# A change to a kernel

A Trainium2 kernel in raw Bass. Each change is traced through the code before it is run; then its result is given, and at the end why.

## The inputs

From the reference program:

~~~python
D_MODEL = 1024
BATCH = 1
SEQ = 512
DEPTH = 1
D_MIX = D_MODEL
D_ATTN = D_MIX // 2
D_LRU = D_MIX - D_ATTN
HEAD_DIM = 64
N_ATTN_HEADS = D_ATTN // HEAD_DIM
N_LRU_BLOCKS = 8
LRU_BLOCK = D_LRU // N_LRU_BLOCKS
CONV_WIDTH = 4
LRU_C = 8.0
Q_BLOCK = 128
N_GROUPS = 4
EXPERTS_PER_GROUP = 4
N_EXPERTS = N_GROUPS * EXPERTS_PER_GROUP
TOP_K_IN_GROUP = 2
D_EXPERT = D_MODEL // 2
LN_EPS = 1e-5
RMS_EPS = 1e-6
NEG_INF = -1e30
DEEPNORM_ALPHA = (2.0 * DEPTH) ** 0.25
DEEPNORM_BETA = (8.0 * DEPTH) ** -0.25
D_IN = 3 * D_ATTN + N_ATTN_HEADS + 2 * D_LRU
_first_inputs = first_inputs
_narrow_inputs = first_inputs
GRID_W = 64
CTX_LEN = 256
NA_HEADS = 8
NA_WIN_R = 8
NA_WIN_C = 16
GQA_HEADS = 8
GQA_KV_HEADS = 2
ROPE_THETA = 10000.0
N_EXPERTS_2 = 32
TOP_K = 4
D_FF = D_MODEL
SWIGLU_LIMIT = 7.0
SWIGLU_ALPHA = 1.702
EXPERT_BLOCK = 128
NORM_EPS = 1e-6
NA_WIDTH = NA_HEADS * HEAD_DIM
GQA_WIDTH = GQA_HEADS * HEAD_DIM
GQA_KV_WIDTH = GQA_KV_HEADS * HEAD_DIM
def setup_inputs(seed=0):
    out = dict(first_inputs(seed))
    for name, value in second_inputs(seed + 1).items():
        if name != "x":
            out[name + "_2"] = value
    return out
def setup_inputs(seed=0):
    import zlib
    import numpy as np
    out = dict(_drawn_inputs(seed))
    spreads = {}
    factors = {'ctx_2': 6.953,
     'c_ctx_2': 2.818,
     'b_mod_2': 8.0,
     'g_pre_mix_2': 8.0,
     'g_post_mix_2': 8.0,
     'g_pre_ffn_2': 8.0,
     'g_post_ffn_2': 28.038,
     'rpb_2': 51.382,
     'g_qnorm_2': 8.0,
     'g_knorm_2': 8.0,
     'b_router_2': 47.466,
     'b_gu_2': 43.319,
     'b_dn_2': 64.0}
    for name, (base, spread) in spreads.items():
        noise = np.random.default_rng([zlib.crc32(name.encode()), seed]).standard_normal(out[name].shape)
        drawn = base * np.exp(spread * noise) if base else spread * noise
        out[name] = __import__('jax').numpy.asarray(drawn.astype(out[name].dtype))
    for name, factor in factors.items():
        out[name] = (out[name] * factor).astype(out[name].dtype)
    return out
~~~

## The kernel

This version passes the check below. Parts that the changes do not touch are left out, as marked.

~~~python
from collections import namedtuple
from contextlib import ExitStack, contextmanager
import concourse.bass as bass
from concourse import mybir
F32 = mybir.dt.float32
F32R = mybir.dt.float32r
I32 = mybir.dt.int32
U32 = mybir.dt.uint32
ALU = mybir.AluOpType
ACT = mybir.ActivationFunctionType
AX = mybir.AxisListType
P = 128
D = 1024
KD = D // P
T = 512
TT = T // P
# ... lines 17 to 21 left out
ALPHA = 2.0 ** 0.25
NEG = -1e30
SLOTS = 6
HI_SLOTS = 3
AHEAD = 2
CHUNK = 2048
# ... lines 28 to 33 stand in the diff
    return eng.matmul(out, a[1], b[0], start=False, stop=stop)
def chain(eng, sem):
    count = [0]
    def link(ins):
        count[0] += 1
        ins.then_inc(sem, 1)
        eng.wait_ge(sem, count[0])
# ... lines 41 to 43 left out
    before = nc.snapshot_sems()
# ... lines 45 to 50 left out
def sems(nc, ctx, prefix, *names):
    return namedtuple("Semaphores", names)(*[nc.alloc_semaphore(name=f"{prefix}_{n}") for n in names])
def stream_sems(nc, ctx, prefix, k, used=None, after=None, offset=0, more_hi=(), slots=SLOTS):
    s = Parts()
    s.hi_made = nc.alloc_semaphore(name=f"{prefix}_hi_made")
    s.lo_made = nc.alloc_semaphore(name=f"{prefix}_lo_made")
    s.chunk_used = used if used is not None else nc.alloc_semaphore(name=(f"{prefix}_chunk_used"))
    s.after, s.offset, s.ahead, s.ahead_landed = after, offset, 0, ()
# ... lines 59 to 61 left out
    s.landed = [nc.alloc_semaphore(name=(f"{prefix}_landed{i}")) for i in range(slots)]
# ... lines 63 to 65 left out
def load_chunk(sp, k, s, src, c, per=0, j=0):
    slots = len(s.raw)
    if per or c >= slots:
        sp.wait_ge(s.chunk_used, used_by(s, c - slots, per, j))
# ... lines 70 to 72 left out
    sp.dma_start(dst, src).then_inc(s.landed[c % slots], 16)
def load_ahead(nc, k, block, name, srcs):
    if not srcs:
        return
    here = nc.alloc_semaphore(name=f"{name}_ahead")
# ... lines 78 to 82 left out
def landed(eng, s, c, per=0, j=0):
    slots = len(s.raw)
# ... lines 85 to 90 left out
    eng.wait_ge(s.landed[c % slots], (per // slots) * 16 * j + 16 * (c // slots + 1))
def make_hi(act, k, s, c, per=0, j=0, whole=False):
    landed(act, s, c, per, j)
    if whole:
        act.wait_ge(s.hi_made, per * j + c)
        act.sem_inc(s.hi_made, 1)
# ... lines 97 to 100 left out
def make_lo(dve, k, s, c, per=0, j=0, whole=False):
    dve.wait_ge(s.hi_made, per * j + c + 1)
    if whole:
        dve.wait_ge(s.lo_made, per * j + c)
        dve.sem_inc(s.lo_made, 1)
# ... lines 106 to 108 left out
def chunk_halves(pe, k, s, c, width, per=0, j=0):
# ... lines 110 to 116 left out
    rows = [("conv_w", a["conv_w"].rearrange("o w (j p) -> (o w j) p", p=P)),
            ("conv_b", a["conv_b"].rearrange("o (j p) -> (o j) p", p=P)),
            ("b_rg", a["b_rg"].rearrange("o (j p) -> (o j) p", p=P)),
            ("b_ig", a["b_ig"].rearrange("o (j p) -> (o j) p", p=P)),
            ("lam", a["lru_lambda"].rearrange("o (j p) -> (o j) p", p=P)),
            ("g_lru", a["g_lru"].rearrange("o (j p) -> (o j) p", p=P)),
# ... lines 123 to 139 left out
class Modulation:
    def __init__(self, nc, name, jobs, acc, pairs, slots, early):
        self.jobs, self.acc, self.pairs, self.slots = jobs, acc, pairs, slots
        self.s = sems(nc, None, name, "acc", "summed", "reduced", "chain", "put", "rows_turned", "rows_made")
        self.landed = [nc.alloc_semaphore(name=f"{name}_landed{i}") for i in range(len(slots))]
# ... lines 145 to 148 left out
        self.place = [c % len(slots) if c < first else early + (c - first) % (len(slots) - early) for c in range(total)]
    def use(self, c):
        return self.place[:c].count(self.place[c])
    def ready(self, u):
        return [i for i in range(len(self.jobs)) if u >= 0 and u * MOD_PER <= KD * i + KD - 1 < (u + 1) * MOD_PER]
    def load(self, pool, c):
        slot, n = self.place[c], self.use(c)
        if n:
            pool.wait_ge(self.s.acc, [b for b in range(c) if self.place[b] == slot][-1] + 1)
        _, w, _, piece = self.jobs[c // KD][0:4]
        src = w[0, c % KD * P:(c % KD + 1) * P, piece * D:(piece + 1) * D]
        pool.dma_start(self.slots[slot], src).then_inc(self.landed[slot], 16)
    def accumulate(self, k, dve, u):
        for c in range(u * MOD_PER, min((u + 1) * MOD_PER, len(self.place))):
            i, kd = c // KD, c % KD
            acc, chunk, cond = self.acc[i % NACC], self.slots[self.place[c]], self.jobs[i][0]
            scale = k.silu[:, KD * cond + kd:KD * cond + kd + 1]
            dve.wait_ge(self.landed[self.place[c]], 16 * (self.use(c) + 1))
# ... lines 167 to 183 left out
    def put(self, k, dve, jobs):
        for i in jobs:
            _, _, block, piece, kind, target, gain, _ = self.jobs[i]
            at = block * NBIAS + piece * KD
            bias, total = k.bias_cols[:, at:at + KD], k.small[:, 96 + KD * (i % 2):96 + KD * (i % 2) + KD]
            pair = k.psum[:, self.pairs[i % 2]:self.pairs[i % 2] + 2, :].rearrange("p b (m n) -> p (b m) n", n=P)
            dve.wait_ge(self.s.summed, i + 1)
            dve.tensor_reduce(total, pair, AX.X, ALU.add).then_inc(self.s.reduced, 1)
            dve.wait_ge(self.s.reduced, i + 1)
            if kind == "plain":
                dve.tensor_tensor(target, total, bias, ALU.add).then_inc(self.s.put, 1)
                continue
            ins = dve.scalar_tensor_tensor(out=target, in0=total, scalar=1.0, in1=bias, op0=ALU.add, op1=ALU.add)
            if kind == "gain":
                ins.then_inc(self.s.chain, 1)
                dve.wait_ge(self.s.chain, sum(job[4] == "gain" for job in self.jobs[:i + 1]))
# ... lines 200 to 205 left out
    def copy_rows(self, k, act):
        n = len(self.jobs)
        act.wait_ge(self.s.rows_turned, 1)
        act.activation(k.arena[0:n * KD, ROWS_AT:ROWS_AT + P], k.psum[0:n * KD, 6, 0:P], ACT.Copy).then_inc(self.s.rows_made, 1)
    def store_rows(self, k, sp):
        sp.wait_ge(self.s.rows_made, 1)
        for i, job in enumerate(self.jobs):
            k.mod_stores += 1
            sp.dma_start(job[7].rearrange("o (k p) -> (o k) p", p=P),
                         k.arena[i * KD:(i + 1) * KD, ROWS_AT:ROWS_AT + P]).then_inc(k.mod_stored, 16)
ZEROS_AT = 24596
def first_in(nc, k, a, xn, u, chunks, whole, ada, acc, later, held):
    rows, nrows = column_rows(a)
    outs = [(n, use, i) for n, ch in enumerate(chunks) for use in ch["uses"]
            for i in range(TT if use["kind"] == "T" else 2)]
    after = [sum(o[0] <= n for o in outs) for n in range(len(chunks))]
# ... lines 222 to 230 left out
    PAIRS, TURN = (2, 4), (6, 7, 2, 3, 4, 5, 6, 7)
    with stage(nc) as ctx:
# ... lines 233 to 370 left out
        def _(act):
# ... lines 372 to 381 left out
            for i in range(KD):
# ... lines 383 to 385 left out
                act.activation(whole[i % 2], k.psum[:, TURN[i], :], ACT.Identity, bias=k.mod["sh1"][:, i:i + 1],
                               scale=k.mod["sc1"][:, i:i + 1]).then_inc(s.whole, 1)
# ... lines 388 to 403 left out
        def _(dve):
            link = chain(dve, s.chain)
            def accumulate(i, kd):
                c, kk = NQ * i + kd // 2, kd % 2
                chunk = ada[c].rearrange("p (k n) -> p k n", k=2)[:, kk, :]
                scale = k.silu[:, kd:kd + 1]
# ... lines 410 to 419 left out
            def put(i, name, extra):
                pair = k.psum[:, PAIRS[i]:PAIRS[i] + 2, :].rearrange("p b (m n) -> p (b m) n", n=P)
# ... lines 422 to 474 left out
def normalise(nc, k, name, src, ntt, width, dst, centre, eps, gain=None, bias=None, store=None, gate=None):
    halves = width // 512
    with stage(nc) as ctx:
        s = sems(nc, ctx, name, "rows", "chain", "ready", "root", "done", "stored")
# ... lines 479 to 549 left out
def column_chunk(w, first, width=256):
# ... lines 551 to 747 left out
def attend(nc, k, name, spec, probs, turned, make, first=(), ahead=()):
# ... lines 749 to 774 left out
    logits = k.psum[:, 0:4, :].rearrange("p (b a) n -> p b (a n)", b=2)
    with stage(nc) as ctx:
# ... lines 777 to 887 left out
        def _(dve):
# ... lines 889 to 891 left out
            def find_max(u):
                h, t = u // TILES, u % TILES
                dve.wait_ge(s.scored, u + 1)
                if spec.bias is not None:
                    part, bias = spec.bias(logits[:, u % 2, :], h, t)
# ... lines 897 to 907 left out
            def scale(u):
# ... lines 909 to 945 left out
    spec.splits, spec.bias, spec.late = False, None, {}
# ... lines 947 to 958 left out
        rows = slice(HD * (h % 2), HD * (h % 2) + HD)
# ... lines 960 to 1049 left out
def block_one_mixer(nc, k, a):
    w_1, w_2 = a["w_ada"], a["w_mod_2"]
    g_ffn = col(k, "g_ffn", 0, KD)
    mod, gate = k.mod, k.gate_rows
# ... lines 1054 to 1059 left out
    arena = k.arena
    def beside_in(nc):
        acc = [k.rows[:, 0, :], k.rows[:, 1, :], k.pair[:].rearrange("p a n -> p (a n)"), arena[:, 23060:23060 + D]]
        slots = [arena[:, c:c + D] for c in (16384, 17408, 0, 1024, 2048, 3072)]
# ... lines 1064 to 1110 left out
    branches.whole = [x[:, j, :] for x in (o, lru) for j in range(4)]
# ... lines 1112 to 1115 left out
    branches.columns = (k.mod_turned, k.mod_columns.rearrange("c (j p) -> (c j) p", p=P))
    spare = k.ring[:, 0:2, :].rearrange("p a (b n) -> p (a b) n", n=D)
    u = k.ring[:, 2:4, :].rearrange("p a (b n) -> p (a b) n", n=T)
    rows = [k.rows[:, 0, :]] + [k.ring[:, 4 + i // 2, D * (i % 2):D * (i % 2) + D] for i in range(4)]
# ... lines 1120 to 1133 left out
def project_and_normalise(nc, k, name, first, mixed, weights, tmp, upper, lower, last, rows, routers, xn, u):
    W = sum(ws.shape[1] for ws, _ in routers)
    router, bias = router_weights(k, W), router_bias(k, W)
# ... lines 1137 to 1144 left out
    with stage(nc) as ctx:
        s = sems(nc, ctx, name, "rows", "router", "last", "w_hi", "w_lo", "multiplied", "emptied", "chain", "squared1", "inverted1",
                 "rooted1", "mixed", "squared2", "inverted2", "rooted2", "done", "turned", "put", "scored", "stored", "m_hi", "m_lo", "b_squared", "b_summed",
                 "meant1", "meant2", "columns", "summed", "b_inverted", "b_rooted", "half", "part")
# ... lines 1149 to 1240 left out
        def _(act):
            def square(t, src, out, total, done):
                act.activation(out, src, ACT.Square, accum_out=total[:, t:t + 1]).then_inc(done, 1)
            def root(t, inv, out, ready, done):
# ... lines 1245 to 1250 left out
            def branch_in(t):
# ... lines 1252 to 1254 left out
                act.activation(tmp[:, t % 2, :], x_rows(k.psum[:, 0:2, :]), ACT.Copy,
                               scale=branch_root[:, 2 * t:2 * t + 1]).then_inc(s.part, 1)
            def spread(t, meant, minus, out, total, done):
                act.wait_ge(meant, t + 1)
# ... lines 1259 to 1276 left out
            if first:
                for kk in range(KD):
                    if kk % 2 == 0:
                        act.activation(hi[kk // 2], raw[kk // 2], ACT.Copy).then_inc(s.w_hi, 1)
                    act.activation(mixed[0][kk], first.whole[kk], ACT.Copy, scale=first.gain[kk]).then_inc(s.m_hi, 1)
                for part, squares in zip(first.parts, first.squares):
                    act.activation(squares, part, ACT.Square).then_inc(s.b_squared, 1)
# ... lines 1284 to 1331 left out
        def _(dve):
            link = chain(dve, s.chain)
            def invert(t, src, scale, eps, inv, ready):
                link(dve.tensor_scalar(inv[:, t:t + 1], src, scale, eps, ALU.mult, ALU.add))
                dve.reciprocal(inv[:, t:t + 1], inv[:, t:t + 1]).then_inc(ready, 1)
            def mean(t, total, minus, meant):
                dve.tensor_scalar(minus[:, t:t + 1], total[:, t:t + 1], -1.0 / D, None, ALU.mult).then_inc(meant, 1)
# ... lines 1339 to 1344 left out
            def mix_in(t):
                x, part = k.x[:, t, :], tmp[:, t % 2, :]
                if first:
                    gate = rows[0][0]
# ... lines 1349 to 1381 left out
            def take_out(t):
                x, out, scale, shift = k.x[:, t, :], xn[:, t, :], rows[3 - (not first)][0], rows[4 - (not first)][0]
# ... lines 1384 to 1433 left out
def route(nc, k, name, experts, top, groups, m):
    E, G = experts, groups
    W = E + G
    R = k.route
    NI = R.max_items + 1
# ... lines 1439 to 1448 stand in the diff
            for x in shape:
                n *= x
            ap = k.arena[:, ROUTE_AT + at[0]:ROUTE_AT + at[0] + n]
            at[0] += n
            if len(shape) == 1:
                return ap
            letters = "abcd"[:len(shape)]
            return ap.rearrange(f"p ({' '.join(letters)}) -> p {' '.join(letters)}",
                                **{x: y for x, y in zip(letters, shape)})
        bias, logits = router_bias(k, W), take(TT, W)
        scores, cand = take(TT, E), take(TT, E)
        best, first, chosen = take(TT, top), take(TT), take(top, TT, E)
        total, shifted, picked = take(TT), take(TT, top), take(TT + 1, E)
        below = take(P)
# ... lines 1463 to 1482 stand in the diff
                for half in range(2):
                    sp.dma_start(k.rows[32 * half:32 * half + m.experts].rearrange("p a d -> p (a d)"), b_up
                                 ).then_inc(R.bias_landed, 16)
            sp.wait_ge(s.items, 1)
# ... lines 1487 to 1499 stand in the diff
                for r in range(1, top):
# ... lines 1501 to 1506 stand in the diff
            pe.matmul(k.psum[:, 1, 0:(TT + 1) * E], k.before[:], picked.rearrange("p t e -> p (t e)"), start=True, stop=False)
            for t in range(TT):
                ins = pe.matmul(k.psum[:, 1, (t + 1) * E:(TT + 1) * E], k.ones[:], wide(picked[:, t, :], 1, TT - t),
                                start=False, stop=t == TT - 1)
# ... lines 1511 to 1517 stand in the diff
        def _(act):
            if G:
                act.wait_ge(s.gexp_in, 1)
# ... lines 1521 to 1524 left out
        def _(dve):
            link = chain(dve, s.chain)
# ... lines 1527 to 1538 left out
            dve.sem_inc(s.logits, 1)
# ... lines 1540 to 1565 left out
            dve.sem_inc(s.chosen, 1)
            dve.tensor_tensor(shifted, best, wide(best[:, :, 0], 2, top), ALU.subtract).then_inc(s.wexp_in, 1)
# ... lines 1568 to 1573 left out
            dve.sem_inc(s.weighed, 1)
            dve.wait_ge(s.ranked, 1)
# ... lines 1576 to 1584 left out
            link(dve.tensor_reduce(R.expert_f[:, 0:NI], cmp, AX.X, ALU.add))
            link(dve.tensor_scalar(R.expert_f[:, 0:NI], R.expert_f[:, 0:NI], E - 1.0, None, ALU.min))
            link(dve.tensor_copy(R.expert_i[:, 0:NI], R.expert_f[:, 0:NI]))
            dve.sem_inc(s.items, 1)
# ... lines 1589 to 1592 left out
            for r in range(top):
                link(dve.tensor_tensor(cand, chosen[:, r], pos, ALU.mult))
                link(dve.tensor_reduce(posf[:, :, r], cand, AX.X, ALU.add))
            link(dve.tensor_copy(pos_i.bitcast(I32), posf))
# ... lines 1597 to 1622 stand in the diff
    w, first = part
    rows = w[bass.ds(e, 1)].rearrange(m.row_view, p=P)
    per = CHUNK // m.width
# ... lines 1626 to 1632 stand in the diff
    KPC = CHUNK // m.width
    BANKS = m.width // 512
    nA = nC = KD // KPC
# ... lines 1636 to 1642 stand in the diff
        at[0] += n
        return (k.arena_r if rounded else k.arena)[0:rows, at[0] - n:at[0]]
    def tiles(n, rounded=False):
        return take(n * P, rounded).rearrange("p (k n) -> p k n", k=n)
    xg = take(D)
    xw = [tiles(KD) for _ in range(2)] if WHOLE else None
    x_hi, x_lo = [tiles(KD, True) for _ in range(2)], [tiles(KD, True) for _ in range(2)]
    h = take(m.width)
    gate, sig, prod = (take(m.width) for _ in range(3))
    h_hi, h_lo = tiles(FK, True), tiles(FK, True)
    ysb = take(D).rearrange("p (h n) -> p h n", h=2)
    idx, to_row = take(1).bitcast(I32), take(1).bitcast(I32)
# ... lines 1655 to 1668 left out
    with stage(nc) as ctx:
        s = sems(nc, ctx, name, "idx", "to_row", "settled", "gathered", "x_turned", "x_whole", "x_hi", "x_lo", "part_read",
# ... lines 1671 to 1676 left out
        PAIRS = (R.max_items - 1) // 2
        @block.sync
        def _(sp):
            def up(e, part, c0, per, j):
# ... lines 1681 to 1683 left out
            def down(e, c0, per, j):
# ... lines 1685 to 1693 left out
            if biased:
                for t in range(TT):
                    sp.wait_ge(s.y_made, t + 1)
                    sp.dma_start(m.y[t * P:(t + 1) * P, :], first_y[t]).then_inc(R.y_ready, 16)
            with sp.Fori(0, PAIRS) as i:
                for p in (1, 2):
                    j = 2 * i + p
                    with sp.If(j < n):
                        e = expert(j)
                        up(e, m.gate, -nB, PER, j)
                        down(expert(j - 1), nA - nB, PER, j)
                        up(e, m.up, nA, PER, j)
            down(expert(n - 1), -nB, PER, n)
            then.sync(sp)
        @block.gpsimd
        def _(pool):
            n = pool.value_load(R.last[0:1, 0:1], min_val=0, max_val=R.max_items - 1) + 1
            def gather(j, first=False):
                if not first:
                    pool.wait_ge(s.gathered, 16 * j)
                pool.tensor_copy(idx, R.ids[:, bass.ds(j, 1)]).then_inc(s.idx, 1)
                pool.wait_ge(s.idx, j + 1)
# ... lines 1716 to 1737 stand in the diff
                    with pool.If(j < n):
                        gather(j + 1)
                        scatter(j - 1)
            scatter(n - 1)
            pool.wait_ge(s.y_stored, 16 * n + 16)
            pool.sem_inc(s.finished, 1)
        @block.tensor
        def _(pe):
            n = pe.value_load(R.last[0:1, 0:1], min_val=0, max_val=R.max_items - 1) + 1
            def turn_x(j, first=False):
                pe.wait_ge(s.gathered, 16 * j + 16)
# ... lines 1749 to 1762 left out
            def up(p, half, c0, per, j, before=None):
# ... lines 1764 to 1785 left out
            def down(j, c0, per, jj):
                pe.wait_ge(s.h_lo, jj)
                for q in range(nB):
                    w = chunk_halves(pe, k, ss, c0 + q, D, per, jj)
                    if q == 0:
                        pe.wait_ge(s.y_put, j + 1)
# ... lines 1792 to 1820 left out
            pe.wait_ge(s.gathered, 32)
# ... lines 1822 to 1842 left out
        def _(act):
# ... lines 1844 to 1853 left out
            def sigmoid(j, free=True):
                if m.swiglu:
# ... lines 1856 to 1858 left out
                    act.activation(sig, gate, ACT.Sigmoid, scale=1.702).then_inc(s.sig, 1)
# ... lines 1860 to 1864 left out
                act.wait_ge(s.h_turned, j + 1)
                part, banks = turned_banks(h_hi, FK)
                act.activation(part, banks, ACT.Copy).then_inc(s.h_hi, 1)
# ... lines 1868 to 1874 stand in the diff
            make_hi(act, k, ss, 0)
            if biased:
                for t in range(TT):
# ... lines 1878 to 1882 left out
            for c in range(nA + nC):
                if c >= 2:
                    make_hi(act, k, ss, c, whole=c in WHOLE)
                if c == nA - 1:
                    read_x(1, 1)
                if c == nA + 1:
                    if not m.swiglu:
                        act.wait_ge(ss.chunk_used, FIRST + nA)
                    sigmoid(0, False)
            with act.Fori(0, PAIRS) as i:
                for p in (1, 2):
                    j = 2 * i + p
                    with act.If(j < n):
                        for l in range(PER):
# ... lines 1897 to 1900 left out
                            if l == nA + 2:
                                if not m.swiglu:
                                    act.wait_ge(ss.chunk_used, PER * j + (FIRST - nB + nA))
                                sigmoid(j)
                        act.wait_ge(ss.chunk_used, PER * j + (FIRST + nA))
# ... lines 1906 to 1915 left out
        def _(dve):
            n = dve.value_load(R.last[0:1, 0:1], min_val=0, max_val=R.max_items - 1) + 1
            def select(dst, j, sem):
                dve.tensor_scalar(dst[0:64, :], wide(k.half_row[:, 0], 1, P), R.expert_f[0:64, bass.ds(j, 1)], None,
                                  ALU.is_equal).then_inc(sem, 1)
# ... lines 1921 to 1930 left out
            def clip_gate(j, used):
                dve.wait_ge(ss.chunk_used, used + FIRST)
                dve.tensor_scalar(gate, up_banks(0), 7.0, None, ALU.min).then_inc(s.part_read, 1)
            def glu_gate(j):
                dve.wait_ge(s.sig, j + 1)
                dve.tensor_tensor(gate, gate, sig, ALU.mult).then_inc(s.scaled, 1)
# ... lines 1937 to 1946 left out
            def silu_up(j, used):
# ... lines 1948 to 1951 left out
                dve.sem_inc(s.h_part, 1)
            dve.sem_inc(ss.chunk_used, FIRST)
# ... lines 1954 to 1980 left out
            if biased:
                dve.wait_ge(R.y_ready, 16 * TT)
            with dve.Fori(0, PAIRS) as i:
                for p in (1, 2):
                    j = 2 * i + p
                    with dve.If(j < n):
# ... lines 1987 to 2003 left out
                        if biased:
                            select(sel_up[(p + 1) % 2], j + 1, s.sel_up)
                        lo_x(j + 1, (p + 1) % 2)
            if m.swiglu:
# ... lines 2008 to 2011 left out
            lo_h(n - 1)
            for q in range(1, nB):
                make_lo(dve, k, ss, -nB + q, PER, n)
# ... lines 2015 to 2032 stand in the diff
        sp.wait_ge(finished, 1)
        rows_of(0)
        rows_of(1)
        rows_of(2)
        rows_of(3)
        for i, src in enumerate(ahead):
# ... lines 2039 to 2044 stand in the diff
        def square(t):
            act.wait_ge(s.normed, t + 1)
            act.activation(xn[:, t, :], k.x[:, t, :], ACT.Square, accum_out=squares[:, t:t + 1]).then_inc(s.squared, 1)
        def apply(t):
            act.wait_ge(s.ready2, t + 1)
            act.activation(rstd2[:, t:t + 1], inv2[:, t:t + 1], ACT.Sqrt).then_inc(s.root2, 1)
            act.wait_ge(s.root2, t + 1)
# ... lines 2052 to 2062 stand in the diff
        square(1)
        apply(0)
        spread(3)
        root(2)
        square(2)
        apply(1)
        root(3)
        square(3)
        apply(2)
        apply(3)
# ... lines 2073 to 2084 stand in the diff
            x = k.x[:, t, :]
            dve.wait_ge(s.spread, t + 1)
            link(dve.tensor_scalar(inv[:, t:t + 1], spreads[:, t:t + 1], 1.0 / D, 1e-5, ALU.mult, ALU.add))
            dve.reciprocal(inv[:, t:t + 1], inv[:, t:t + 1]).then_inc(s.ready, 1)
            if t == 0:
                dve.wait_ge(s.affine, 32)
            link(dve.scalar_tensor_tensor(out=x, in0=x, scalar=minus[:, t:t + 1], in1=gain, op0=ALU.add, op1=ALU.mult))
            dve.wait_ge(s.root, t + 1)
            dve.scalar_tensor_tensor(out=x, in0=x, scalar=rstd[:, t:t + 1], in1=bias, op0=ALU.mult,
                                     op1=ALU.add).then_inc(s.normed, 1)
        def mean(t):
            dve.wait_ge(s.squared, t + 1)
# ... lines 2097 to 2113 left out
def combine_and_store(nc, k, y, gain_dram, gate_dram, out, finished):
    R = k.route
    total = k.arena[:, 4096:4096 + TT * D].rearrange("p (t d) -> p t d", t=TT)
    squared = k.arena[:, 8192:8192 + TT * D].rearrange("p (t d) -> p t d", t=TT)
    gain, gate = k.rows[:, 0, :], k.rows[:, 1, :]
    inv, rstd, squares = (k.small[:, 4 * i:4 * i + TT] for i in range(3))
    s = sems(nc, None, "cs", "rows", "chain", "squared", "ready", "root", "done", "stored")
    landed_y = [nc.alloc_semaphore(name=f"cs_y{i}") for i in range(TT)]
    HALF = D // 2
    def sync(sp):
        sp.dma_start(gain, gain_dram.partition_broadcast(P)).then_inc(s.rows, 16)
        sp.dma_start(gate, gate_dram.partition_broadcast(P)).then_inc(s.rows, 16)
        sp.wait_ge(finished, 1)
        for t in range(TT):
            sp.dma_start(total[:, t, :], y[t * P:(t + 1) * P, :]).then_inc(landed_y[t], 16)
# ... lines 2129 to 2134 left out
    def scalar(act):
        def square(t):
            act.wait_ge(landed_y[t], 16)
            act.activation(squared[:, t, :], total[:, t, :], ACT.Square, accum_out=squares[:, t:t + 1]).then_inc(s.squared, 1)
        def root(t):
            act.wait_ge(s.ready, t + 1)
            act.activation(rstd[:, t:t + 1], inv[:, t:t + 1], ACT.Sqrt).then_inc(s.root, 1)
# ... lines 2142 to 2149 left out
    def vector(dve):
        link = chain(dve, s.chain)
        def mean(t):
            dve.wait_ge(s.squared, t + 1)
            link(dve.tensor_scalar(inv[:, t:t + 1], squares[:, t:t + 1], 1.0 / D, 1e-6, ALU.mult, ALU.add))
            dve.reciprocal(inv[:, t:t + 1], inv[:, t:t + 1]).then_inc(s.ready, 1)
        def apply(t):
            dve.wait_ge(s.root, t + 1)
# ... lines 2158 to 2163 left out
        link(dve.tensor_tensor(gain, gain, gate, ALU.mult))
# ... lines 2165 to 2171 left out
        apply(3)
    then = Parts()
    then.sync, then.scalar, then.vector = sync, scalar, vector
# ... lines 2175 to 2181 stand in the diff
    xn = k.arena[:, 0:TT * D].rearrange("p (t d) -> p t d", t=TT)
    experts(nc, k, "e1", m, lambda nc, finished: combine_and_normalise(
        nc, k, a, k.y_dram, k.gate_rows[1:2, :], xn, [column_chunk(a["w_in_2"][0], c) for c in IN2_FIRST], finished))
# ... lines 2185 to 2209 left out
def bias_table(nc, k, table, copies):
    flat, mask = bias_rows_of(k)
    rows = flat.rearrange("p (m c) -> p m c", c=48)
# ... lines 2213 to 2218 left out
    with stage(nc) as ctx:
        s = sems(nc, ctx, "rpb", "flip", "rounded", "multiplied", "put")
# ... lines 2221 to 2253 left out
def second_in(nc, k, a, xn, u, uc, ctx_x, ctx_n, chunks, qb, kb, tables, ahead):
# ... lines 2255 to 2260 left out
    after = [sum(o[0] <= n for o in outs) for n in range(len(chunks))]
# ... lines 2262 to 2271 left out
    whole, ctx_whole = k.pair, k.pair
# ... lines 2273 to 2275 left out
    with stage(nc) as ctx:
        s = sems(nc, ctx, "in2", "multiplied", "emptied", "turned", "whole", "u_hi", "u_lo", "ctx_loaded", "ctx_ready",
                 "ctx_root", "ctx_done", "ctx_turned", "ctx_whole", "ctx_hi", "ctx_lo", "rot_loaded", "q_mean", "q_root",
                 "k_mean", "k_root", "rotated", "bias_loaded", "chain", "chain_act")
        stored = [nc.alloc_semaphore(name=f"in2_stored{i}") for i in range(4)]
        ss = stream_sems(nc, ctx, "in2", k, used=s.multiplied, after=after, slots=4)
# ... lines 2282 to 2301 left out
        def _(pe):
            def turn_x(i):
                if i >= 2:
                    pe.wait_ge(s.whole, i - 1)
# ... lines 2306 to 2354 left out
        def _(act):
            def put_x(i):
# ... lines 2357 to 2360 left out
                act.activation(out, psum, ACT.Identity, bias=k.mod["sh1_2"][:, i:i + 1],
                               scale=k.mod["sc1_2"][:, i:i + 1]).then_inc(s.whole, 1)
                act.wait_ge(s.whole, i + 1)
                act.activation(u[0][:, i, :], whole[:, i % 2, :], ACT.Copy).then_inc(s.u_hi, 1)
            def put_ctx(bank):
# ... lines 2366 to 2368 left out
                for i in range(2):
                    kk = 2 * bank + i
                    act.activation(ctx_whole[:, bank % 2, i * CTX:(i + 1) * CTX], k.psum[:, 4 + bank, i * CTX:(i + 1) * CTX],
                                   ACT.Identity, bias=k.mod["shc"][:, kk:kk + 1],
                                   scale=k.mod["scc"][:, kk:kk + 1]).then_inc(s.ctx_whole, 1)
# ... lines 2374 to 2501 left out
def neighbour_attention(nc, k, a, qa, ka, va, oat):
# ... lines 2503 to 2527 left out
    def bias(logits, h, t):
# ... lines 2529 to 2540 left out
        rows = slice(HD * (h % 2), HD * (h % 2) + HD)
        return oat[0][rows, h // 2, :], oat[1][rows, h // 2, :], rows
    spec.products, spec.bias, spec.mix, spec.out = products, bias, mix, out
# ... lines 2544 to 2605 left out
def grouped_attention(nc, k, a, qr, kr, kvb, obt):
# ... lines 2607 to 2616 left out
    spec.bias = None
    def asked(h):
        dst, rows = queries[:, h % 2, :], slice(HD, P)
# ... lines 2620 to 2632 left out
        rows = slice(HD * (h % 2), HD * (h % 2) + HD)
# ... lines 2634 to 2645 left out
    def make(nc, ctx):
        s = sems(nc, ctx, "gqp", "v_hi", "v_lo")
# ... lines 2648 to 2664 left out
def merge(nc, k, branches, gate_b, fourth, zt, following):
# ... lines 2666 to 2668 left out
    with stage(nc) as ctx:
        s = sems(nc, ctx, "mg", "gate_b", "w_hi", "w_lo", "multiplied", "emptied", "second", "z", "z_hi", "next_hi")
        next_landed = [nc.alloc_semaphore(name=f"mg_next{i}") for i in range(3)]
# ... lines 2672 to 2693 left out
        def _(act):
            def z_hi(f):
                act.wait_ge(s.z, f + 1)
                out, whole = from_grid(zt[0][:, f, :], gates[0][:, f, :])
                act.activation(out, whole, ACT.Copy).then_inc(s.z_hi, 1)
# ... lines 2699 to 2713 left out
        def _(dve):
# ... lines 2715 to 2720 left out
            def gate(c, i):
# ... lines 2722 to 2727 left out
            def z_lo(f):
                dve.wait_ge(s.z_hi, f + 1)
                out, whole = from_grid(zt[1][:, f, :], gates[0][:, f, :])
# ... lines 2731 to 2755 left out
def block_two_mixer(nc, k, a):
# ... lines 2757 to 2766 left out
    def use_f(dst, j0, first, uu, tokens, scale=1.0):
# ... lines 2768 to 2812 left out
    rows = [k.arena[:, 20480 + D * i:20480 + D * (i + 1)] for i in range(4)]
    weights = ([k.hi_ring[:, i, :] for i in range(HI_SLOTS)] + [fourth], [k.ring_lo[:, i, :] for i in range(4)],
               [k.ring[:, i, :] for i in range(4)])
    mixed = [[x[:, kk, :] for kk in range(KD)] for x in zt]
    project_and_normalise(nc, k, "out2", None, mixed, weights, area(12288, 2, D), 2, 2, following[3],
                          list(zip(rows, (a["g_post_mix_2"][0], k.gate_rows[2], k.gate_rows[7], k.gate_rows[6]))),
                          [(a["w_router_2"][0], a["b_router_2"][0])], area(0, TT, D), area(16384, KD, T))
# ... lines 2820 to 2826 stand in the diff
    experts(nc, k, "e2", m, lambda nc, finished: combine_and_store(
        nc, k, k.y_dram, a["g_post_ffn_2"][0], k.gate_rows[3], out[0], finished))
def program(nc, a, out):
    with ExitStack() as ctx:
        def sb(name, shape, dtype=F32):
            return ctx.enter_context(nc.sbuf_tensor("sb_" + name, shape, dtype))
# ... lines 2833 to 2839 left out
        k.ident, k.ones, k.before, k.causal = (sb(n, [P, P]) for n in ("ident", "ones", "before", "causal"))
        k.neg_sel = sb("neg_sel", [P, NH, P])
        k.iota, k.token, k.half_row = sb("iota", [P, P]), sb("token", [P, TT]), sb("half_row", [64, 1])
        k.rows = sb("rows", [P, 2, D])
        k.pair = sb("pair", [P, 2, 512])
# ... lines 2845 to 2853 left out
        k.arena, k.arena_r = sb_twice("arena", [P, ARENA])
        k.psum = ctx.enter_context(nc.psum_tensor("psum_all", [P, 8, 512], F32))
        k.route = Parts()
        k.route.expert_i, k.route.expert_f = sb("expert_i", [P, 48], I32), sb("expert_f", [P, 48])
        k.route.ids, k.route.dest = sb("ids", [P, 48], I32), sb("dest", [P, 48], I32)
        k.route.last, k.route.weight = sb("last", [P, 1], I32), sb("weight", [P, TT, 4])
        k.route.share, k.comb = sb("share", [P, 48]), sb("comb", [P, TT, 32])
        k.branch_gates = nc.dram_tensor("branch_gates", (2, D, T), F32).ap()
        k.rpb_pad = nc.dram_tensor("rpb_pad", (RPB_SIZE,), F32).ap()
        k.rpb_rows = nc.dram_tensor("rpb_rows", (P, NH * GRID_H * 48), F32).ap()
# ... lines 2864 to 2870 stand in the diff
        block_one_moe(nc, k, a)
        block_two_mixer(nc, k, a)
        block_two_moe(nc, k, a, out)
_INS = ["x", "c", "w_ada", "b_ada", "w_in", "b_f", "conv_w", "conv_b", "w_rg", "b_rg", "w_ig", "b_ig", "lru_lambda",
        "g_attn", "g_lru", "w_out", "ln1_g", "ln1_b", "w_grp", "b_grp", "w_exp", "b_exp", "w_e_gate", "w_e_up",
        "w_e_down", "ln2_g", "ln2_b", "c_2", "ctx_2", "c_ctx_2", "w_mod_2", "b_mod_2", "g_pre_mix_2",
        "g_post_mix_2", "g_pre_ffn_2", "g_post_ffn_2", "w_in_2", "rpb_2", "g_qnorm_2", "g_knorm_2", "w_out_a_2",
        "w_out_b_2", "w_o_2", "w_router_2", "b_router_2", "w_gu_2", "b_gu_2", "w_dn_2", "b_dn_2"]
# ... lines 2879 to 2894 left out
~~~

## The check

Each version is built for the chip and then run in the instruction-level simulator with its race detector on. The run must end, and the outputs must be finite and agree with the reference within bounds. A version can fail by a data race, a semaphore race, a deadlock, NaN or inf, wrong values, a read of memory that it has not written, or a refusal by the build. The simulator fills memory that was never written with NaN and refuses most reads of bytes that still belong to an earlier tile.

## Change 1, to the kernel above

~~~diff
--- before.py
+++ after.py
@@ -28,6 +28,7 @@
 ARENA = 24832
 ROWS_AT = 24700
 ROUTE_AT = 8192
+SKIP = 4096
 def split3(eng, out, a, b, start, stop):
     eng.matmul(out, a[0], b[0], start=start, stop=False)
     eng.matmul(out, a[0], b[1], start=False, stop=False)
@@ -1439,10 +1440,11 @@
     R.ahead_landed = [nc.alloc_semaphore(name=f"{name}_ahead{i}") for i in range(chunks_ahead(m))]
     R.y_ready = nc.alloc_semaphore(name=f"{name}_y_ready")
     R.bias_landed = nc.alloc_semaphore(name=f"{name}_bias_landed")
+    biased = m.bias is not None
+    columns = 2 * NI if biased else NI
     with stage(nc) as ctx:
         s = sems(nc, ctx, name, "chain", "gexp_in", "gexp", "wexp_in", "wexp", "chosen",
-                 "ranked", "slots", "listed", "items", "zeroed", "logits", "weighed", "comb")
-        zero = k.arena[:, 0:D]
+                 "ranked", "slots", "listed", "items", "logits", "weighed", "comb", "placed", "slot_hot")
         at = [0]
         def take(*shape):
             n = 1
@@ -1463,20 +1465,17 @@
         counts, blocks, upto, start = take(E), take(E), take(E), take(E)
         pos, posf, cmp = take(TT, E), take(TT, top), take(NI, E)
         pos_i, slot_i, item_i, slot_f, item_f = (take(TT, top) for _ in range(5))
-        place, dest, empty = take(TT), take(NI), take(NI)
+        place, dest, empty = take(TT, top), take(NI), take(NI)
+        slot_hot, item_hot = take(TT * top, P), take(TT * top, columns)
         shares = [take(TT, E) for _ in range(top)]
-        slot_hot, item_hot = take(TT * top, P), take(TT * top, 2 * NI)
+        row, far = take(NI), take(NI)
         if G:
             g_cand, g_hot, g_best, g_shift, g_total = (
                 take(TT, G), take(TT, G), take(TT), take(TT, G), take(TT))
         block = ctx.enter_context(nc.Block())
         @block.sync
         def _(sp):
-            if m.bias is None:
-                sp.wait_ge(s.zeroed, 1)
-                for t in range(TT):
-                    sp.dma_start(m.y[t * P:(t + 1) * P, :], zero).then_inc(R.y_ready, 16)
-            else:
+            if biased:
                 b_up, b_down = m.bias
                 sp.dma_start(k.pair[0:m.experts].rearrange("p a d -> p (a d)"), b_down).then_inc(R.bias_landed, 16)
                 sp.wait_ge(s.logits, 1)
@@ -1487,13 +1486,10 @@
             e = sp.value_load(R.expert_i[0:1, 0:1], min_val=0, max_val=E - 1)
             for c, src in enumerate(first_chunks(m, e)):
                 sp.dma_start(k.ring[:, c, :].rearrange("p (a b) -> p a b", a=src.shape[1]), src).then_inc(R.ahead_landed[c], 16)
-            if m.bias is None:
-                sp.wait_ge(R.y_ready, 16 * TT)
         @block.gpsimd
         def _(pool):
-            if m.bias is None:
-                pool.memset(zero, 0.0).then_inc(s.zeroed, 1)
-            else:
+            pool.memset(k.arena[:, 0:D], 0.0)
+            if biased:
                 pool.wait_ge(s.weighed, 1)
                 for r in range(top):
                     pool.tensor_tensor(shares[r], chosen[:, r], wide(R.weight[:, :, r], 2, E), ALU.mult).then_inc(s.comb, 1)
@@ -1501,6 +1497,11 @@
                     pool.wait_ge(s.comb, top + r - 1)
                     pool.tensor_tensor(k.comb[:] if r == top - 1 else shares[0], shares[0], shares[r],
                                        ALU.add).then_inc(s.comb, 1)
+            pool.wait_ge(s.placed, 1)
+            for t in range(TT):
+                for r in range(top):
+                    pool.tensor_scalar(slot_hot[:, t * top + r, :], k.iota[:], slot_f[:, t, r:r + 1], None,
+                                       ALU.is_equal).then_inc(s.slot_hot, 1)
         @block.tensor
         def _(pe):
             pe.wait_ge(s.chosen, 1)
@@ -1511,7 +1512,8 @@
             ins.then_inc(s.ranked, 1)
             for i in range(TT * top):
                 pe.wait_ge(s.slots, i + 1)
-                ins = pe.matmul(k.psum[:, 3, 0:2 * NI], slot_hot[:, i, :], item_hot[:, i, :], start=i == 0,
+                pe.wait_ge(s.slot_hot, i + 1)
+                ins = pe.matmul(k.psum[:, 3, 0:columns], slot_hot[:, i, :], item_hot[:, i, :], start=i == 0,
                                 stop=i == TT * top - 1)
             ins.then_inc(s.listed, 1)
         @block.scalar
@@ -1597,26 +1599,35 @@
             link(dve.tensor_scalar(slot_i.bitcast(I32), pos_i.bitcast(I32), P - 1, None, ALU.bitwise_and))
             link(dve.tensor_scalar(item_i.bitcast(I32), pos_i.bitcast(I32), 7, None, ALU.logical_shift_right))
             link(dve.tensor_copy(slot_f, slot_i.bitcast(I32)))
+            dve.sem_inc(s.placed, 1)
             link(dve.tensor_copy(item_f, item_i.bitcast(I32)))
-            link(dve.tensor_scalar(place, k.token[:], 1.0, None, ALU.add))
+            for r in range(top):
+                ins = dve.tensor_scalar(place[:, :, r], k.token[:], 1.0 + (0 if biased else r * T), None, ALU.add)
+            link(ins)
             for t in range(TT):
                 for r in range(top):
                     pair = t * top + r
-                    dve.tensor_scalar(slot_hot[:, pair, :], k.iota[:], slot_f[:, t, r:r + 1], None, ALU.is_equal)
-                    dve.tensor_scalar(item_hot[:, pair, 0:NI], k.iota[:, 0:NI], item_f[:, t, r:r + 1],
-                                      place[:, t:t + 1], ALU.is_equal, ALU.mult)
-                    dve.tensor_scalar(item_hot[:, pair, NI:2 * NI], k.iota[:, 0:NI], item_f[:, t, r:r + 1],
-                                      R.weight[:, t, r:r + 1], ALU.is_equal, ALU.mult).then_inc(s.slots, 1)
+                    ins = dve.tensor_scalar(item_hot[:, pair, 0:NI], k.iota[:, 0:NI], item_f[:, t, r:r + 1],
+                                            place[:, t, r:r + 1], ALU.is_equal, ALU.mult)
+                    if biased:
+                        ins = dve.tensor_scalar(item_hot[:, pair, NI:2 * NI], k.iota[:, 0:NI], item_f[:, t, r:r + 1],
+                                                R.weight[:, t, r:r + 1], ALU.is_equal, ALU.mult)
+                    ins.then_inc(s.slots, 1)
             dve.wait_ge(s.listed, 1)
             listed = k.psum[:, 3, 0:NI]
-            link(dve.tensor_scalar(dest, listed, 0.0, None, ALU.is_equal))
-            link(dve.tensor_scalar(dest, dest, k.token[:, 0:1], None, ALU.mult))
-            link(dve.tensor_tensor(dest, dest, listed, ALU.add))
-            link(dve.tensor_scalar(empty, listed, 0.0, float(T + 1), ALU.is_equal, ALU.mult))
-            link(dve.scalar_tensor_tensor(out=dest, in0=dest, scalar=-1.0, in1=empty, op0=ALU.add, op1=ALU.add))
-            link(dve.tensor_copy(R.dest[:, 0:NI], dest))
-            link(dve.tensor_scalar(R.ids[:, 0:NI], R.dest[:, 0:NI], T - 1, None, ALU.bitwise_and))
-            link(dve.tensor_copy(R.share[:, 0:NI], k.psum[:, 3, NI:2 * NI]))
+            link(dve.tensor_scalar(empty, listed, 0.0, None, ALU.is_equal))
+            link(dve.tensor_scalar(dest, empty, k.token[:, 0:1], None, ALU.mult))
+            link(dve.scalar_tensor_tensor(out=row, in0=listed, scalar=-1.0, in1=empty, op0=ALU.add, op1=ALU.add))
+            link(dve.scalar_tensor_tensor(out=far, in0=dest, scalar=float(SKIP), in1=row, op0=ALU.mult, op1=ALU.add))
+            if biased:
+                link(dve.tensor_copy(R.ids[:, 0:NI], far))
+                link(dve.tensor_tensor(dest, dest, row, ALU.add))
+                link(dve.scalar_tensor_tensor(out=dest, in0=empty, scalar=float(T), in1=dest, op0=ALU.mult, op1=ALU.add))
+                link(dve.tensor_copy(R.dest[:, 0:NI], dest))
+                link(dve.tensor_copy(R.share[:, 0:NI], k.psum[:, 3, NI:2 * NI]))
+            else:
+                link(dve.tensor_copy(R.dest[:, 0:NI], far))
+                link(dve.tensor_scalar(R.ids[:, 0:NI], R.dest[:, 0:NI], SKIP * P - SKIP + T - 1, None, ALU.bitwise_and))
 def chunks_ahead(m):
     return min(SLOTS, 2 * KD * m.width // CHUNK)
 def up_chunks(m, e, part):
@@ -1626,7 +1637,7 @@
     return [rows[:, i * per:(i + 1) * per, first:first + m.width] for i in range(KD // per)]
 def first_chunks(m, e):
     return (up_chunks(m, e, m.gate) + up_chunks(m, e, m.up))[0:chunks_ahead(m)]
-Experts = namedtuple("Experts", "width experts gate up down row_view bias down_bias swiglu whole x y")
+Experts = namedtuple("Experts", "width experts top gate up down row_view bias down_bias swiglu whole x y")
 def experts(nc, k, name, m, ending):
     R = k.route
     FK = m.width // P
@@ -1636,7 +1647,7 @@
     nB = FK // 2
     PER = nA + nB + nC
     WHOLE = m.whole
-    HT_BEFORE = nA - 1
+    HT_BEFORE = max(1, nA - 2)
     biased = m.bias is not None
     at = [0]
     def take(n, rounded=False, rows=P):
@@ -1716,22 +1727,26 @@
                 if not first:
                     pool.wait_ge(s.x_turned, j)
                 pool.sem_inc(s.settled, 1)
-                pool.indirect_dma_start(xg, None, m.x, bass.IndirectOffsetOnAxis(ap=idx.bitcast(U32), axis=0)
-                                        ).then_inc(s.gathered, 16)
+                pool.indirect_dma_start(xg, None, m.x, bass.IndirectOffsetOnAxis(ap=idx.bitcast(U32), axis=0),
+                                        bounds_check=T - 1, oob_is_err=False).then_inc(s.gathered, 16)
             def scatter(j):
                 pool.wait_ge(s.y_stored, 16 * j + 16)
                 pool.tensor_copy(to_row, R.dest[:, bass.ds(j, 1)]).then_inc(s.to_row, 1)
                 pool.wait_ge(s.to_row, j + 1)
                 pool.wait_ge(s.y_put, j + 2)
                 pool.sem_inc(s.settled, 1)
-                pool.indirect_dma_start(m.y, bass.IndirectOffsetOnAxis(ap=to_row.bitcast(U32), axis=0),
-                                        ysb.rearrange("p h n -> p (h n)"), None, compute_op=ALU.add
-                                        ).then_inc(s.y_stored, 16)
+                rows, place = ysb.rearrange("p h n -> p (h n)"), bass.IndirectOffsetOnAxis(ap=to_row.bitcast(U32), axis=0)
+                if biased:
+                    pool.indirect_dma_start(m.y, place, rows, None, compute_op=ALU.add).then_inc(s.y_stored, 16)
+                else:
+                    pool.indirect_dma_start(m.y, place, rows, None, bounds_check=m.top * T - 1,
+                                            oob_is_err=False).then_inc(s.y_stored, 16)
             pool.sem_inc(s.y_put, 1)
-            pool.dma_start(m.y[T + P:T + 2 * P, 0:TT], k.token[:]).then_inc(s.y_stored, 16)
+            pool.dma_start(m.y[4 * T:4 * T + P, 0:TT], k.token[:]).then_inc(s.y_stored, 16)
             gather(0, True)
             gather(1)
-            pool.wait_ge(R.y_ready, 16 * TT)
+            if biased:
+                pool.wait_ge(R.y_ready, 16 * TT)
             with pool.Fori(0, PAIRS) as i:
                 for p in (1, 2):
                     j = 2 * i + p
@@ -1868,7 +1883,7 @@
             def put_y(j):
                 act.wait_ge(s.y_stored, 16 * j + 16)
                 act.activation(ysb.rearrange("p h n -> p (h n)"), k.psum[:, YB:YB + 2, :].rearrange("p b n -> p (b n)"),
-                               ACT.Copy, scale=R.share[:, bass.ds(j, 1)]).then_inc(s.y_put, 1)
+                               ACT.Copy, scale=R.share[:, bass.ds(j, 1)] if biased else 1.0).then_inc(s.y_put, 1)
             if biased:
                 act.wait_ge(s.comb_turned, 1)
                 act.activation(comb_t, k.psum[0:m.experts, YB, :], ACT.Copy).then_inc(s.comb_read, 1)
@@ -2015,18 +2030,19 @@
             then.vector(dve)
 def combine_and_normalise(nc, k, a, y, gate_dram, xn, ahead, finished):
     R = k.route
-    got = k.arena[:, 4096:4096 + TT * D].rearrange("p (m d) -> p m d", d=D)
+    got = k.arena[:, 4096:4096 + 2 * TT * D].rearrange("p (m d) -> p m d", d=D)
     gate, gain, bias = k.rows[:, 0, :], k.rows[:, 1, :], k.pair.rearrange("p a n -> p (a n)")
     at = k.small
     sums, minus, spreads = (at[:, 4 * i:4 * i + TT] for i in range(3))
     inv, rstd, squares = at[:, 80:84], at[:, 84:88], at[:, 88:92]
     inv2, rstd2 = at[:, 92:96], at[:, 96:100]
-    s = sems(nc, None, "cx", "gate", "affine", "weights", "chain", "meant", "spread", "ready", "root", "normed", "squared",
+    s = sems(nc, None, "cx", "gate", "affine", "weights", "weighted", "chain", "meant", "spread", "ready", "root", "normed", "squared",
              "ready2", "root2")
-    landed_y = [nc.alloc_semaphore(name=f"cx_y{i}") for i in range(TT)]
+    landed_y = [nc.alloc_semaphore(name=f"cx_y{i}") for i in range(2 * TT)]
     def sync(sp):
         def rows_of(t):
-            sp.dma_start(got[:, t, :], y[t * P:(t + 1) * P, :]).then_inc(landed_y[t], 16)
+            for r in range(2):
+                sp.dma_start(got[:, 2 * t + r, :], y[r * T + t * P:r * T + (t + 1) * P, :]).then_inc(landed_y[2 * t + r], 16)
         sp.dma_start(gate, gate_dram[0].partition_broadcast(P)).then_inc(s.gate, 16)
         sp.dma_start(gain, a["ln2_g"][0].partition_broadcast(P)).then_inc(s.affine, 16)
         sp.dma_start(bias, a["ln2_b"][0].partition_broadcast(P)).then_inc(s.affine, 16)
@@ -2039,6 +2055,9 @@
             sp.dma_start(k.ring[:, i, :].rearrange("p (a b) -> p a b", a=src.shape[1]), src).then_inc(s.weights, 16)
         sp.wait_ge(s.weights, 16 * len(ahead))
     def scalar(act):
+        def weigh(t):
+            act.wait_ge(landed_y[2 * t], 16)
+            act.activation(got[:, 2 * t, :], got[:, 2 * t, :], ACT.Copy, scale=R.weight[:, t, 0:1]).then_inc(s.weighted, 1)
         def root(t):
             act.wait_ge(s.ready, t + 1)
             act.activation(rstd[:, t:t + 1], inv[:, t:t + 1], ACT.Sqrt).then_inc(s.root, 1)
@@ -2052,11 +2071,15 @@
             act.activation(xn[:, t, :], k.x[:, t, :], ACT.Copy, scale=rstd2[:, t:t + 1])
         def spread(t):
             act.wait_ge(s.meant, t + 1)
-            act.activation(got[:, t, :], k.x[:, t, :], ACT.Square, bias=minus[:, t:t + 1],
+            act.activation(got[:, 2 * t, :], k.x[:, t, :], ACT.Square, bias=minus[:, t:t + 1],
                            accum_out=spreads[:, t:t + 1]).then_inc(s.spread, 1)
+        weigh(0)
+        weigh(1)
         spread(0)
+        weigh(2)
         spread(1)
         root(0)
+        weigh(3)
         square(0)
         spread(2)
         root(1)
@@ -2073,12 +2096,15 @@
     def vector(dve):
         link = chain(dve, s.chain)
         def add(t):
-            x, mine = k.x[:, t, :], got[:, t, :]
-            dve.wait_ge(landed_y[t], 16)
+            x, mine, other = k.x[:, t, :], got[:, 2 * t, :], got[:, 2 * t + 1, :]
+            dve.wait_ge(s.weighted, t + 1)
+            dve.wait_ge(landed_y[2 * t + 1], 16)
+            link(dve.scalar_tensor_tensor(out=other, in0=other, scalar=R.weight[:, t, 1:2], in1=mine,
+                                          op0=ALU.mult, op1=ALU.add))
             if t == 0:
                 dve.wait_ge(s.gate, 16)
-            link(dve.tensor_tensor(mine, mine, gate, ALU.mult))
-            link(dve.scalar_tensor_tensor(out=x, in0=x, scalar=ALPHA, in1=mine, op0=ALU.mult, op1=ALU.add,
+            link(dve.tensor_tensor(other, other, gate, ALU.mult))
+            link(dve.scalar_tensor_tensor(out=x, in0=x, scalar=ALPHA, in1=other, op0=ALU.mult, op1=ALU.add,
                                           accum_out=sums[:, t:t + 1]))
             dve.tensor_scalar(minus[:, t:t + 1], sums[:, t:t + 1], -1.0 / D, None, ALU.mult).then_inc(s.meant, 1)
         def affine(t):
@@ -2175,7 +2201,7 @@
     return then
 def block_one_moe(nc, k, a):
     k.route.max_items = 23
-    m = Experts(width=512, experts=16, gate=(a["w_e_gate"][0], 0), up=(a["w_e_up"][0], 0), down=a["w_e_down"][0],
+    m = Experts(width=512, experts=16, top=2, gate=(a["w_e_gate"][0], 0), up=(a["w_e_up"][0], 0), down=a["w_e_down"][0],
                 row_view="a (k p) n -> p (a k) n", bias=None, down_bias=None, swiglu=False, whole=(),
                 x=k.xn_dram, y=k.y_dram)
     route(nc, k, "r1", 16, 2, 4, m)
@@ -2820,7 +2846,7 @@
 def block_two_moe(nc, k, a, out):
     k.route.max_items = 47
     w_gu = a["w_gu_2"][0]
-    m = Experts(width=1024, experts=32, gate=(w_gu, 0), up=(w_gu, 1024), down=a["w_dn_2"][0],
+    m = Experts(width=1024, experts=32, top=4, gate=(w_gu, 0), up=(w_gu, 1024), down=a["w_dn_2"][0],
                 row_view="a (k p) n -> p (a k) n", bias=[a["b_gu_2"][0], a["b_dn_2"][0]], down_bias=2048, swiglu=True,
                 whole=(), x=k.xn_dram, y=k.y_dram)
     route(nc, k, "r2", 32, 4, 0, m)
@@ -2864,7 +2890,7 @@
         k.mod_stored, k.mod_stores = nc.alloc_semaphore(name="mod_stored"), 0
         k.rpb_rows_made = nc.alloc_semaphore(name="rpb_rows_made")
         k.xn_dram = nc.dram_tensor("xn_dram", (T, D), F32).ap()
-        k.y_dram = nc.dram_tensor("y_dram", (T + 2 * P, D), F32).ap()
+        k.y_dram = nc.dram_tensor("y_dram", (4 * T + P, D), F32).ap()
         k.gate_rows = nc.dram_tensor("gate_rows", (8, D), F32).ap()
         k.mod_columns = nc.dram_tensor("mod_columns", (2, CHUNK), F32).ap()
         block_one_mixer(nc, k, a)
~~~

### Trace

1. Hunks in order.
- `SKIP = 4096` is new.
- `route` adds `biased` and `columns`, drops `s.zeroed`, and adds `s.placed` and `s.slot_hot`.
- `place` grows to (TT, top), `item_hot` becomes `columns` wide, and `row` and `far` are new.
- The zero fill of `m.y` and its `y_ready` traffic go for the unbiased case. Pool now memsets `arena[:, 0:D]` always and makes `slot_hot`.
- PE also waits on `s.slot_hot`. Bank 3 columns become `columns`.
- DVE builds `place` per r, and `dest` and `ids` by new arithmetic.
- `Experts` gains `top`. `HT_BEFORE` becomes `max(1, nA - 2)`.
- The gather is bounds-checked. The unbiased scatter becomes a plain bounds-checked write. The token store moves to rows 4T.
- `put_y` scales by 1.0 when unbiased.
- `combine_and_normalise` reads two rows per token into `got`, now 8192 columns, with `weigh` and `s.weighted`.
- `y_dram` has 4T+P rows.

2. Route space, larger case (E=32, top=4, NI=48, G=0). Printed takes: logits, scores and cand 384; best, first and chosen 532; total, shifted and picked 180; below 128; counts to start 128; pos, posf and cmp 1680; five small ones 80; place, dest and empty 112; slot_hot 2048; item_hot 1536; shares 512; row and far 96. The sum is 7416, ending at 8192+7416 = 15608 of 24832. It closes.

3. `slot_hot` handoff. DVE writes `slot_f` through `link`, which waits, and only then runs `dve.sem_inc(s.placed, 1)`. Pool waits `s.placed` ≥ 1, reads `slot_f` and `k.iota`, both SBUF, and writes `slot_hot`. Trips: pair 0 raises slot_hot to 1, pair 7 to 8, and the last to 8 (r1) or 16 (r2). PE waits `s.slots` and `s.slot_hot` at i+1, in the same t*top+r order. Does each increment cover its data? Each is attached to its own instruction, and the Trainium skill (GPSIMD Engine Reference) says a Pool write completes when the data has landed for all eight cores. Each core reads only its own partitions. Can Pool be stuck before this? In r2 it first waits `s.weighed`, which DVE raises before `s.ranked`, and DVE waits on no printed Pool result in that stretch. It closes.

4. `place` and `item_hot`. For each r, `place[:, :, r]` = token + 1 + r*512 when unbiased, at most 1024. Only the last op is linked, but VectorE is strict FIFO, so waiting for the last covers the earlier ones. When unbiased, `ins` is the only item op. When biased, it is the second of two, in order. The matmul covers 0:24 or 0:96 columns, matching `columns`.

5. Decode. For a filled slot `empty`=0, `dest`=0, `row`=listed-1 and `far`=row. For an empty slot at partition p `empty`=1, `dest`=p, `row`=-1+1=0 and `far`=4096p. The greatest is 127*4096 = 520192, exact in fp32; as a byte offset with 4096-byte rows it is 2,130,706,432, below 2^31. Unbiased `ids`: the mask is 4096*127 + 511 = 520703. A filled row of 700 gives 188, its token; an empty one keeps 4096p. Biased `ids` = `far`. Biased `dest`: a filled slot gives listed-1, an empty one p + 0 + 512, the old dump rows. `listed` in PSUM is the sole PSUM tensor input of each op, so the operands are legal.

6. Does an empty slot at p=0 escape the bound, since `far` = 0? Its scatter would overwrite y row 0. Slot is pos & 127 and item is pos >> 7, with an expert's run beginning at a block start and filling from 0. Every used item therefore has slot 0 filled. Only items ≥ n have it empty. `scatter(j - 1)` and `scatter(n - 1)` stop at n-1. The extra `gather(n)` merely reads token 0. Items: at most 1024/128 + 15 = 23, the limit set. It closes.

7. Skipped gather rows. Who writes those bytes of `xg` first? `xg = take(D)` is the first take, at arena 0:1024. `pool.memset(k.arena[:, 0:D], 0.0)` writes exactly that, before `stage` ends. The printed `apply` in the normalising step likewise ends with an activation that carries no increment, so the stage exit carries the order there too. Later skips keep finite older rows. In r1 this area held the old zero tile. In r2 the preceding stage holds `area(0, TT, D)` as `xn`; its stores have an `s.stored` semaphore, though its wait is left out. NaN from unwritten bytes closes.

8. Scatter and y rows. Unbiased `dest` for filled slots is r*512 + token, unique over 0..1023, so all 1024 rows are written once and the zero fill is no longer needed. Empty slots give ≥4096 > `m.top * T - 1` = 1023 and are skipped. The token store goes to rows 2048..2175 of 2176 and is waited for as `y_stored` ≥ 16 by scatter(0). Scatter j waits 16j+16, so no two writes overlap. In block two, the accumulates into dump rows 512..639 meet rows block one wrote, finite, and share is 0 there. Bias rows 0..511 are ordered by `y_ready` 64. The removed fill leaves no printed unguarded unbiased wait on `y_ready`: both Pool's and DVE's are under `if biased`.

9. `R.share` is no longer written for block one. Its read in `put_y` is replaced by 1.0. `R.weight` is applied instead: `got[2t]` by weight 0 on ACT, and `got[2t+1]` by weight 1 on DVE. `R.weight` is its own buffer, and the printed experts code does not rewrite it.

10. `got` now spans arena 4096..12288. What lived there in e1? Takes for width 512: xg 1024; x_hi to 3072; x_lo to 5120; h to 5632; gate, sig and prod to 7168; h_hi and h_lo to 8192; ysb to 9216; idx and to_row to 9218. SP loads after `finished`, which Pool raises after `y_stored` ≥ 16n+16. So every scatter has read ysb and to_row. Could gather(n) still read idx? In the loop DVE makes `lo_x(j + 1)` before `lo_h(n - 1)`. PE's `down` waits `h_lo`, and y_put for item n-1 follows it. DVE could not split x(n) before it was gathered and turned. The new columns close.

11. Combine trips. t=0: ACT waits `landed_y[0]` and raises weighted to 1. DVE waits that and `landed_y[1]`, writes `other`, gates it, adds to x and raises meant. ACT's spread then writes `got[0]`, after DVE's read. t=3 uses got[6] and got[7] of eight. Deadlock? `weigh(3)` stands after `root(0)`, which needs DVE's first ready. If DVE ran add(3) before affine(0), they would lock. The call order is left out. Original ACT order put square(0), which needs affine(0)'s result, ahead of spread(2), so an early affine is natural, but this stays a small risk.

12. `HT_BEFORE`. Block one: KPC=4, nA=2, and the value was 1 and is max(1, 0) = 1, unchanged. Block two: KPC=2, nA=4, and the value goes from 3 to 2. PE turns h one chunk earlier. Whether DVE or ACT has finished h without needing that chunk's `chunk_used`, and whether the banks are free, rests on left-out lines. No printed wait shows a cycle.

13. Weighing. No printed line leads to a fault. The riskiest new access is the skipped gather into `xg`, closed by Pool's memset of the same columns, with the wide `got` load closed by `sp.wait_ge(finished, 1)`. Remaining doubt lies in `HT_BEFORE` for block two and the unseen DVE order in combine, both of which would appear as deadlock. The forecast is a pass.

Verdict before the run: it passes the check (chance of passing: 80 in 100).

### Result

The version passed the check. It also gave the right result on a Trainium2 chip.

## Why change 1 passed

A near version produced NaN or inf:

~~~text
NonfiniteError: xn_dram has 1024 nan elements, 100% of the runs that the gather moves
~~~

From that version to this one (the hunks that bear on the fault; one other is left out):

~~~diff
--- before.py
+++ after.py
@@ -1615,14 +1616,17 @@
             dve.wait_ge(s.listed, 1)
             listed = k.psum[:, 3, 0:NI]
-            link(dve.tensor_scalar(dest, listed, 0.0, 1.0 if biased else float(SKIP), ALU.is_equal, ALU.mult))
-            link(dve.tensor_scalar(dest, dest, k.token[:, 0:1], None, ALU.mult))
-            link(dve.tensor_tensor(dest, dest, listed, ALU.add))
-            link(dve.tensor_scalar(empty, listed, 0.0, T + 1.0 if biased else 1.0, ALU.is_equal, ALU.mult))
-            link(dve.scalar_tensor_tensor(out=dest, in0=dest, scalar=-1.0, in1=empty, op0=ALU.add, op1=ALU.add))
-            link(dve.tensor_copy(R.dest[:, 0:NI], dest))
-            link(dve.tensor_scalar(R.ids[:, 0:NI], R.dest[:, 0:NI], SKIP * P - SKIP + 2 * T - 1 if biased else SKIP * P - SKIP + T - 1,
-                                   None, ALU.bitwise_and))
+            link(dve.tensor_scalar(empty, listed, 0.0, None, ALU.is_equal))
+            link(dve.tensor_scalar(dest, empty, k.token[:, 0:1], None, ALU.mult))
+            link(dve.scalar_tensor_tensor(out=row, in0=listed, scalar=-1.0, in1=empty, op0=ALU.add, op1=ALU.add))
+            link(dve.scalar_tensor_tensor(out=far, in0=dest, scalar=float(SKIP), in1=row, op0=ALU.mult, op1=ALU.add))
             if biased:
+                link(dve.tensor_copy(R.ids[:, 0:NI], far))
+                link(dve.tensor_tensor(dest, dest, row, ALU.add))
+                link(dve.scalar_tensor_tensor(out=dest, in0=empty, scalar=float(T), in1=dest, op0=ALU.mult, op1=ALU.add))
+                link(dve.tensor_copy(R.dest[:, 0:NI], dest))
                 link(dve.tensor_copy(R.share[:, 0:NI], k.psum[:, 3, NI:2 * NI]))
+            else:
+                link(dve.tensor_copy(R.dest[:, 0:NI], far))
+                link(dve.tensor_scalar(R.ids[:, 0:NI], R.dest[:, 0:NI], SKIP * P - SKIP + T - 1, None, ALU.bitwise_and))
 def chunks_ahead(m):
     return min(SLOTS, 2 * KD * m.width // CHUNK)
@@ -1725,5 +1729,5 @@
                 pool.sem_inc(s.settled, 1)
                 pool.indirect_dma_start(xg, None, m.x, bass.IndirectOffsetOnAxis(ap=idx.bitcast(U32), axis=0),
-                                        bounds_check=T if biased else T - 1, oob_is_err=False).then_inc(s.gathered, 16)
+                                        bounds_check=T - 1, oob_is_err=False).then_inc(s.gathered, 16)
             def scatter(j):
                 pool.wait_ge(s.y_stored, 16 * j + 16)
@@ -2886,5 +2890,5 @@
         k.mod_stored, k.mod_stores = nc.alloc_semaphore(name="mod_stored"), 0
         k.rpb_rows_made = nc.alloc_semaphore(name="rpb_rows_made")
-        k.xn_dram = nc.dram_tensor("xn_dram", (T + 1, D), F32).ap()
+        k.xn_dram = nc.dram_tensor("xn_dram", (T, D), F32).ap()
         k.y_dram = nc.dram_tensor("y_dram", (4 * T + P, D), F32).ap()
         k.gate_rows = nc.dram_tensor("gate_rows", (8, D), F32).ap()
~~~

The delicate place is an all-empty item. The loop runs `gather(j + 1)` up to j = n-1, so item n is gathered although no expert uses it, and there even partition 0 is an empty slot. Its index must be out of bounds or name a written row.

In the near version, biased case, an empty slot gave p + 0 - 1 + 513 = 512 + p, and the mask 521215 kept it. With `bounds_check=T if biased else T - 1` the bound was 512, so p = 0 was let through while p = 1..127 were skipped. Row 512 exists only through `(T + 1, D)`, and no printed line writes it. The message fits: 1024 NaN elements are one row of D, and "100%" says nothing else was moved. That the gather is the one of item n is likely; the message does not name it.

Here `far` = `dest`*4096 + `row`: p = 0 gives 0, a written token row, and p ≥ 1 gives at least 4096, above `bounds_check=T - 1`. `R.ids` takes `far`, while `R.dest` separately keeps the dump rows 512 + p. Unused item n is never scattered, since the last is `scatter(n - 1)`. The deciding rule, that a gather may move only written rows, comes from the message; the indices come from the code.

The trace in hindsight. The forecast was right. Steps 5 and 6 decided it: `far` is 0 at p = 0 and 4096p elsewhere, only items from n on have slot 0 empty, and the extra gather "merely reads token 0". That is the point where the near version broke, although step 13 ranked the skipped rows of `xg` as the riskier access.

The recount gives 7416 route columns, mask 520703, 700 to 188, and 23 items.

Steps 11 and 12 left doubts on unseen lines: the order of `add` and `affine`, and `HT_BEFORE` going from 3 to 2 in block two. The pass settles both for deadlock. Step 7's order of the memset before the first gather rested on the left-out body of `stage`, and step 10's list of takes stops before left-out lines.

To carry over. When empty slots are made to skip by an out-of-range index, compute that index at partition 0 and at the bound itself, including for an item gathered ahead but never used, and check that any row still let through has been written.
